# A change to a kernel

A Trainium2 kernel in raw Bass. Each change is traced through the code before it is run; then its result is given, and at the end why.

## The inputs

From the reference program:

~~~python
D_MODEL = 2048
BATCH = 1
SEQ = 256
DEPTH = 1
ATTN_WIDTH = D_MODEL // 2
HEAD_DIM_ATTN = 128
N_HEADS_ATTN = ATTN_WIDTH // HEAD_DIM_ATTN
DILATION_PATTERNS = ((128, 1), (512, 4), (2048, 16))
RET_WIDTH = D_MODEL // 2
N_HEADS_RET = 4
RET_V_DIM = RET_WIDTH // N_HEADS_RET
RET_QK_DIM = RET_V_DIM // 2
RET_CHUNK = 128
MIX_WIDTH = ATTN_WIDTH + RET_WIDTH
IN_SPLIT_SIZES = (ATTN_WIDTH, ATTN_WIDTH, ATTN_WIDTH, ATTN_WIDTH,
                  N_HEADS_RET * RET_QK_DIM, N_HEADS_RET * RET_QK_DIM, RET_WIDTH, RET_WIDTH)
IN_PROJ_WIDTH = sum(IN_SPLIT_SIZES)
IN_SPLIT_IDX = tuple(int(i) for i in np.cumsum(IN_SPLIT_SIZES)[:-1])
NORM_EPS = 1e-6
MASK_VALUE = -1e30
DEPTH_2 = 2
N_A = DEPTH_2 // 2
N_B = DEPTH_2 - N_A
A_QK_DIM = 128
A_V_DIM = 2 * A_QK_DIM
A_HEADS = D_MODEL // A_V_DIM
A_WIDTH = A_HEADS * A_V_DIM
B_HEAD_DIM = 128
B_HEADS = D_MODEL // B_HEAD_DIM
B_WIDTH = B_HEADS * B_HEAD_DIM
BLOCK = 128
NEG = -1e30
EPS = 1e-5
_drawn_inputs = setup_inputs
def setup_inputs(seed=0):
    out = dict(first_inputs(seed))
    for name, value in second_inputs(seed + 1).items():
        if name != "x":
            out[name + "_2"] = value
    return out
def setup_inputs(seed=0):
    import zlib
    import numpy as np
    out = dict(_drawn_inputs(seed))
    spreads = {}
    factors = {'norm_gain': 8.0,
     'b_ada': 3.62,
     'final_gain': 2.694,
     'b_mod_2': 5.839,
     'a_lam_k2_2': 8.0,
     'a_subln_g_2': 8.0,
     'kv_b_mod_2': 8.0}
    for name, (base, spread) in spreads.items():
        noise = np.random.default_rng([zlib.crc32(name.encode()), seed]).standard_normal(out[name].shape)
        drawn = base * np.exp(spread * noise) if base else spread * noise
        out[name] = __import__('jax').numpy.asarray(drawn.astype(out[name].dtype))
    for name, factor in factors.items():
        out[name] = (out[name] * factor).astype(out[name].dtype)
    return out
~~~

## The kernel

This version passes the check below. Parts that the changes do not touch are left out, as marked.

~~~python
import math
from contextlib import ExitStack
import numpy as np
import concourse.bass as bass
from concourse import mybir
F32 = mybir.dt.float32
F32R = mybir.dt.float32r
ALU = mybir.AluOpType
ACT = mybir.ActivationFunctionType
P = 128
D = 2048
SEQ = 256
TT = SEQ // P
KT = D // P
CHUNK = 512
STEP_KT = 2
STEPS = KT // STEP_KT
# ... lines 18 to 24 stand in the diff
RET_HEADS = 4
DIFF_HEADS = 8
FOX_HEADS = 16
# ... lines 28 to 45 left out
STEP_AT = [{h: s for s, h in enumerate(STEP_HALVES)}] + 2 * [{2 * s: s for s in range(1, 19)}]
# ... lines 47 to 75 left out
FRONT += [((q, kt), (q, kt + 1)) for q, kt in
          [(3, 0), (5, 0), (8, 0), (6, 0), (8, 2), (6, 2), (0, 2), (1, 2), (9, 0), (9, 2), (9, 4), (6, 4), (0, 4),
           (1, 4), (7, 0), (7, 2), (7, 4), (0, 6), (1, 6), (6, 6), (7, 6)]
          + [(q, kt) for q in (2, 4, 3, 5) for kt in (2, 4, 6)]
          + [(q, kt) for kt in (8, 10, 12, 14) for q in (2, 4, 3, 5)]
# ... lines 81 to 86 stand in the diff
LOW_AT.update({kt: ROW_AT[2 * kt + 1] + 2 for kt in range(8, KT)})
SHIFT_AT = {1: 3}
SHIFT_AT.update({kt: ROW_AT[2 * kt + 1] + (3 if kt < 8 else 2) for kt in range(2, KT)})
# ... lines 90 to 95 left out
WEIGHT_CHUNKS = sum(n for _, _, n, _ in WEIGHT_RUNS)
# ... lines 97 to 106 left out
def gemv_steps(pair):
    n = PAIR_TILES.get(pair, 0)
    first = HEAD_TILES + sum(k for p, k in PAIR_TILES.items() if p < pair)
    if pair == 4:
        return [(h, first + i) for i, h in enumerate((0, 1, 3, 4, 6, 9, 10))]
    begin, end = {3: (0, 16), 5: (0, 15), 8: (1, 9), 18: (1, 9), 22: (0, 7), 9: (6, 16), 19: (5, 16)}.get(pair, (1, 14))
    return [(begin + i * ((end - begin) / n), first + i) for i in range(n)]
def evac_at(pair):
    return 4 * (pair - sum(p < pair for p in UNIT_PAIRS))
def units_before(pair):
    return UNITS_OF_PAIR * sum(p < pair for p in UNIT_PAIRS)
# ... lines 118 to 123 left out
def rounds_at(pair, h):
# ... lines 125 to 127 left out
    if pair in TURN_ENDS and h == TURN_END_AT:
        return [(TURN_ENDS[pair], r) for r in range(GATED_ROUNDS, TURNS)]
# ... lines 130 to 195 left out
def two_blocks(nc, a, out):
# ... lines 197 to 217 left out
    HEAD_ROOTS = {key: n for n, key in enumerate(k for k in ROOTS if k[0] == "head")}
    ROOTS = {key: n for n, key in enumerate(ROOTS)}
    with ExitStack() as ctx:
# ... lines 221 to 224 left out
        def sem(name):
            return ctx.enter_context(nc.semaphore(name))
        resid = sb("resid", [P, TT, D])
        act_parts = sb("act_parts", [P, KT, 2, SEQ], F32R)
        act_hi, act_lo = act_parts[:, :, 0], act_parts[:, :, 1]
        with nc.sbuf_tensor("late_hi", [P, COVER - LEAD, STEP_KT, CHUNK], F32R) as late_hi, \
                nc.sbuf_tensor("rest_of_q_and_k", [P, (2 * TT - 1) * D], F32), \
                nc.sbuf_tensor("early_hi", [P, LEAD, STEP_KT, CHUNK], F32R) as early_hi:
            pass
        area = sb("area", [P, 3, TT, D])
        Q, K, V = 0, 1, 2
        heads = area[:].rearrange("p w t (u n) -> p w (t u) n", n=SEQ)
        w_hi = sb("w_hi", [P, LEAD, STEP_KT, CHUNK], F32R)
        with nc.sbuf_tensor("raw", [P, SLOTS, STEP_KT, CHUNK], F32) as raw:
            pass
        w_lo = sb("w_lo", [P, SLOTS, STEP_KT, CHUNK], F32R)
        gw = sb("gw", [P, GEMV_RING, D])
        c_act = sb("c_act", [P, D])
# ... lines 243 to 267 left out
        ident = sb("ident", [P, P])
# ... lines 269 to 275 left out
        side = sb("side", [P, 2, CHUNK])
        banks = [psum(f"bank{i}", [P, CHUNK]) for i in range(8)]
        acc_banks, t_bank, s_banks, o_bank = banks[0:4], banks[4], banks[5:7], banks[7]
        ident_landed = sem("ident_landed")
        vecs_landed = sem("vecs_landed")
        c_landed = [sem(f"c_landed{i}") for i in range(2)]
        decays_landed = sem("decays_landed")
        lambda_landed = sem("lambda_landed")
        forget_landed = sem("forget_landed")
        bias_first = sem("bias_first")
        x_landed = [sem(f"x_landed{tt}") for tt in range(TT)]
        raw_landed = [sem(f"raw_landed{i}") for i in range(SLOTS)]
        gw_landed = [sem(f"gw_landed{i}") for i in range(HEAD_RING)]
        rows_landed = sem("rows_landed")
        bias_landed = [sem(f"bias_landed{i}") for i in range(2)]
        stored = sem("stored")
        hi_ready = sem("hi_ready")
        lo_ready = sem("lo_ready")
        half_used = sem("half_used")
# ... lines 295 to 302 left out
        head_kept = sem("head_kept")
# ... lines 304 to 310 left out
        gemv_used = sem("gemv_used")
# ... lines 312 to 324 left out
        unit_kept = sem("unit_kept")
        dve_chain = sem("dve_chain")
        consts_ready = sem("consts_ready")
# ... lines 328 to 333 stand in the diff
        sigmoid_to_dve = sem("sigmoid_to_dve")
        lam_products = sem("lam_products")
        lam_exped = sem("lam_exped")
# ... lines 337 to 351 left out
        def spare(n):
            return probs[:, n % 3 * CHUNK:(n % 3 + 1) * CHUNK]
# ... lines 354 to 359 left out
            if isinstance(value, int) and value <= 0:
                return
            eng.wait_ge(s, value)
# ... lines 363 to 368 stand in the diff
            return decay_table(h + 1) if h + 1 < RET_HEADS else side[:, 1]
        def q_cols(layer, u):
# ... lines 371 to 373 left out
        def k_src(layer, u, tt):
            if is_ret(layer, u):
                c = q_cols(layer, u) + HEAD
                return area[:, Q, tt, c:c + HEAD]
            return area[:, K, tt, u * HEAD:(u + 1) * HEAD]
# ... lines 379 to 388 left out
        def blocks(layer):
            return ((0, 256), (256, 512)) if layer == 0 else ((0, 128), (128, 384))
        def row_of(v):
            return v.rearrange("(a n) -> a n", a=1).broadcast_to([P, v.shape[0]])
        def row_slot(g):
            return g % HEAD_RING if g < 3 * HEAD_RING else g % GEMV_RING
        def row_before(g):
            return next((f for f in range(g - 1, -1, -1) if row_slot(f) == row_slot(g)), None)
        def gemv_slot(g):
            i = row_slot(g)
            if i < GEMV_RING:
                dst = gw[:, i].rearrange("p (t n) -> p t n", t=TT)
            else:
                dst = area[:, (K, V)[i - GEMV_RING], :, 1024:2048]
            return dst, gw_landed[i], 16 * sum(row_slot(f) == i for f in range(g + 1))
        def mod_at(g):
            return (g % 2, g // 2) if g < HEAD_TILES else (g // KT, g % KT)
        ret_qk = area[:, Q, :, 1024:2048].rearrange("p t (h c e) -> p t c h e", c=2, e=HEAD)
        def part(q, tt):
            if q in (6, 7):
                return area[:, K, tt, 1024 + (q - 6) * CHUNK:1024 + (q - 5) * CHUNK]
            which, col = (V, 1024 + (q - 8) * CHUNK) if q >= 8 else (q // 2, q % 2 * CHUNK)
            return area[:, which, tt, col:col + CHUNK]
        def part_scale(q):
            return QK_SCALE if q in (0, 1, 7) else 1.0
        def turn_bank(m, r):
            return banks[4 + r % TURN_BANKS]
        def row_places(layer):
            return area[:, K, 1], area[:, Q, 1]
        def y_place(layer):
            return V if layer else Q
# ... lines 420 to 432 left out
        MOD_SRC = ([(a["t_ada"], D * i) for i in range(3)] + [(a["t_mod0"], D * i) for i in range(3)]
                   + [(a["t_kv_mod"], D * i) for i in range(2)] + [(a["t_mod1"], D * i) for i in range(3)])
        DECAY_LOADS, DECAY_LOADS_AT, BIAS_LOADS_AT = 4, 60, 56
        gate_rows = nc.dram_tensor("gate_rows", (3, D), F32, kind="Internal").ap()
        forget_sums = nc.dram_tensor("forget_sums", (FOX_HEADS, 384), F32, kind="Internal").ap()
# ... lines 438 to 446 stand in the diff
                            (side[:, 0], a["t_fwd"]), (side[:, 1], a["t_bwd"]))[n]
                sp.dma_start(dst, src).then_inc(decays_landed, 16)
            def load_step(row, j):
                sp.dma_start(raw[:, j % SLOTS].rearrange("p k n -> p (k n)"), w_steps[bass.ds(row, P), :]
# ... lines 451 to 457 stand in the diff
                load_step(k * P, k)
                if k == DECAY_LOADS_AT:
                    sp.wait_ge(head_lo, KT)
                if 0 <= k - DECAY_LOADS_AT < DECAY_LOADS:
                    decay_load(k - DECAY_LOADS_AT)
                if 0 <= k - BIAS_LOADS_AT < 2:
                    i = k - BIAS_LOADS_AT
                    sp.dma_start(bias[:, i], a["t_dil"][i]).then_inc(bias_first, 16)
            with sp.Fori(0, WEIGHT_CHUNKS) as i:
                for j in range(STEPS):
                    k = FRONT_STEPS + j
                    sp.wait_ge(half_used, i * STEPS + (k - SLOTS + 1))
                    load_step(i * (STEPS * P) + k * P, j)
            for n in range(2 * TT):
                tt, cols = n // 2, slice(n % 2 * D // 2, (n % 2 + 1) * D // 2)
                sp.wait_ge(resid_ready, 2 * TT + n + 1)
                sp.dma_start(out[0, tt * P:(tt + 1) * P, cols], resid[:, tt, cols]).then_inc(stored, 16)
            sp.wait_ge(stored, 16 * 2 * TT)
        @block.gpsimd
        def _(pool):
            pool.memset(minus_half[:], -0.5).then_inc(consts_ready, 1)
            def load(g):
                dst, landed, _ = gemv_slot(g)
                if row_before(g) is not None:
                    pool.wait_ge(gemv_used, row_before(g) + 1)
                if g == 3 * KT + GEMV_RING - 1:
                    pool.wait_ge(gemv_used, 3 * KT)
                    pool.dma_start(c_act[:], row_of(a["c_2"][0])).then_inc(c_landed[1], 16)
                b, k = mod_at(g)
                src, row = MOD_SRC[b]
                pool.dma_start(dst, src[row + k * P:row + (k + 1) * P].rearrange("p (t n) -> p t n", t=TT)
                               ).then_inc(landed, 16)
                if b - 1 in GATES and k == GEMV_RING - 1:
# ... lines 491 to 495 left out
            def inverse_root(key):
# ... lines 497 to 503 left out
                elif key[0] == "x":
                    pool.wait_ge(consts_ready, 1)
                    pool.wait_ge(x_squared, TT)
                    nc.gpsimd.tensor_scalar(mean_sq[:], square_sums[:], 1.0 / D, NORM_EPS,
# ... lines 508 to 523 left out
            def loads_after(pair):
                steps = gemv_steps(pair)
                for h in range(PAIR_STEPS):
                    if steps_of(pair, h):
                        layer, s = steps_of(pair, h)
                        if root_at(layer, s) is not None:
                            inverse_root(("head", layer, root_at(layer, s)))
                    for i, (at, g) in enumerate(steps):
                        if h <= at < h + 1 and g + GEMV_RING < MODS * KT:
                            if pair in NORM_PAIR and i == max(len(steps) - GEMV_RING, 0):
                                inverse_root(("norm", NORM_PAIR.index(pair), 0))
                                pool.wait_ge(raw_landed[LEAD - 1], 16 * (2 * pair + 3))
                            load(g + GEMV_RING)
                    if steps_of(pair, h):
                        layer, s = steps_of(pair, h)
                        if layer == 2 and 2 <= s + 1 < UNITS[2]:
                            mask_row(s + 1)
                if pair == ATTENTION_PAIR[2] - 1:
                    mask_row(0)
                    mask_row(1)
            pool.wait_ge(x_landed[0], 16)
# ... lines 545 to 551 stand in the diff
                loads_after(p)
                if p == max(PAIR_TILES):
                    store_gate(2)
                if p in NORM_PAIR:
                    inverse_root(("norm", NORM_PAIR.index(p), 1))
                if p == PAIRS - 1:
                    for tt in range(TT):
                        inverse_root(("norm", 2, tt))
# ... lines 560 to 576 stand in the diff
                        held = in_bank_before(n, q, later)
                        if held and held[1]:
                            pe.wait_ge(evacuated, 2 * (CLOSED[1].index(held[0]) + 1))
# ... lines 580 to 582 left out
                for i, (q, kt) in enumerate(FRONT[n]):
# ... lines 584 to 588 left out
                    for tt in range(TT):
                        dst = banks[2 * bank_of(q, later) + tt][:]
                        hi = act_hi[:, kt, tt * P:(tt + 1) * P]
                        lo = act_lo[:, kt, tt * P:(tt + 1) * P]
                        nc.tensor.matmul(dst, hi, w_hi[:, n % LEAD, i], start=(kt == first), stop=False)
                        nc.tensor.matmul(dst, hi, w_lo[:, n % SLOTS, i], start=False, stop=False)
                        last = nc.tensor.matmul(dst, lo, w_hi[:, n % LEAD, i], start=False, stop=(kt == stop - 1))
                last.then_inc(half_used, 1)
            def turn_round(m, src, r):
                wait(pe, turned_lo, TURNS * (m - 1) + (r - TURN_BANKS + 1 if r >= TURN_BANKS else 0))
                bank = turn_bank(m, r)
                for k in range(2):
                    for tt in range(TT):
                        kt = 2 * r + k
                        last = nc.tensor.transpose(bank[:, k * SEQ + tt * P:k * SEQ + (tt + 1) * P],
                                                   src[:, tt, kt * P:(kt + 1) * P], ident[:])
# ... lines 605 to 616 left out
            def unit_half(p, h):
# ... lines 618 to 625 left out
                for k in range(UNIT_KT):
                    kt = UNIT_KT * a + k
                    cols = slice(k * P, (k + 1) * P)
                    if kt == 0:
                        nc.tensor.matmul(bank[:], hi[:, cols], act_parts[:, kt].rearrange("p b t -> p (b t)"),
                                         start=True, stop=False)
                    last = nc.tensor.matmul(bank[:, 0:SEQ], lo[:, cols], act_hi[:, kt], start=False, stop=False)
                    if kt:
                        last = nc.tensor.matmul(bank[:], hi[:, cols], act_parts[:, kt].rearrange("p b t -> p (b t)"),
# ... lines 635 to 641 left out
            def tile_products(c, j, k, tt, w=None):
                kt = STEP_KT * j + k
                w = w_hi[:, j % LEAD] if w is None else w
                dst = acc_banks[2 * c + tt][:]
                hi = act_hi[:, kt, tt * P:(tt + 1) * P]
                lo = act_lo[:, kt, tt * P:(tt + 1) * P]
                nc.tensor.matmul(dst, hi, w[:, k], start=(kt == 0), stop=False)
                nc.tensor.matmul(dst, hi, w_lo[:, j % SLOTS, k], start=False, stop=False)
                return nc.tensor.matmul(dst, lo, w[:, k], start=False, stop=(kt == KT - 1))
# ... lines 651 to 686 left out
            def tile_round(m, i):
                tt, q = TILE_ROUNDS[i]
                wait(pe, turned_lo, TURNS * (m - 1) + (i - TURN_BANKS + 1 if i >= TURN_BANKS else 0))
                for k in range(4):
                    kt = 4 * q + k
                    last = nc.tensor.transpose(turn_bank(m, i)[:, k * P:(k + 1) * P],
                                               resid[:, tt, kt * P:(kt + 1) * P], ident[:])
                last.then_inc(turned, 1)
            def normed_pair(m, layer):
                p = TURN_PAIR[m]
                done = TURNS * (m - 1)
# ... lines 698 to 733 left out
                for h in range(COVER, PAIR_STEPS):
                    if h < STEPS:
                        pe.wait_ge(turned_hi, done + TURNS)
                        pe.wait_ge(turned_lo, done + TURNS)
                    half(p, h)
            def turn_rounds(p, h):
                for m, r in rounds_at(p, h):
# ... lines 741 to 751 left out
                    pe.wait_ge(gated, 8 * layer + TT * (2 * r * P // CHUNK + 1))
                    turn_round(m, area[:, y_place(layer)], r)
            def begun_pair(p):
                m = TURN_PAIR.index(p)
                for h in range(PAIR_STEPS):
                    if p in UNIT_PAIRS and h in (0, 2):
                        pe.wait_ge(turned_hi, TURNS * (m - 1) + (h + 2) * TURNS // 4)
                        pe.wait_ge(turned_lo, TURNS * (m - 1) + (h + 2) * TURNS // 4)
                    elif p not in UNIT_PAIRS and h < STEPS:
                        pe.wait_ge(turned_hi, TURNS * (m - 1) + h + 1)
                        pe.wait_ge(turned_lo, TURNS * (m - 1) + h + 1)
# ... lines 763 to 782 left out
            def scores_step(layer, s):
                units, u0 = UNITS[layer], UNIT0[layer]
                if layer == 0 and s < units:
# ... lines 786 to 789 left out
                    for tt in range(TT):
                        nc.tensor.transpose(t_bank[:, tt * P:(tt + 1) * P], area[:, Q, tt, c:c + HEAD], ident[:])
                    for tt in range(TT):
                        last = nc.tensor.transpose(t_bank[:, SEQ + tt * P:SEQ + (tt + 1) * P],
                                                   k_src(layer, u, tt), ident[:])
                    last.then_inc(t_ready, 1)
                if 0 <= s - 1 < units:
# ... lines 797 to 800 left out
                    else:
                        pe.wait_ge(unit_kept, FIRST_Q_UNIT[layer] + u + 1)
                        q, k = heads[:, Q, u], heads[:, K, u]
# ... lines 804 to 809 left out
                    else:
                        for tt, (c0, c1) in enumerate(blocks(layer)):
# ... lines 812 to 814 left out
            def values_step(layer, s):
                units, u0, o0 = UNITS[layer], UNIT0[layer], OUT0[layer]
                if has_probs(layer, s - 2):
# ... lines 818 to 824 left out
                    for tt, (c0, c1) in enumerate(blocks(layer)):
                        for j in range((c1 - c0) // P):
                            at = j * SEQ + tt * P if layer == 0 else (tt if j == 0 else 2) * P
                            last = nc.tensor.transpose(t_bank[:, at:at + P], src[:, c0 + j * P:c0 + (j + 1) * P],
                                                       ident[:])
                    last.then_inc(t_ready, 1)
                if 0 <= s - 3 < units and out_of(layer, s - 3) is not None:
# ... lines 832 to 845 left out
                    for tt in range(TT):
                        keys = TT if layer == 0 else tt + 1
                        for j in range(keys):
                            at = j * SEQ + tt * P if layer == 0 else (tt if j == 0 else 2) * P
                            last = nc.tensor.matmul(o_bank[:, tt * w:(tt + 1) * w], pt[:, at:at + P],
                                                    area[:, V, j, c:c + w], start=(j == 0), stop=(j == keys - 1))
                    last.then_inc(weighed, 1)
            def forget_scores():
                pe.wait_ge(forget_split, 2)
                pe.wait_ge(t_free, T[("forget_rows",)])
                dst = t_bank[0:FOX_HEADS, 0:SEQ]
                for kt in range(KT):
                    nc.tensor.matmul(dst, wf_hi[:, kt], act_hi[:, kt], start=(kt == 0), stop=False)
                    nc.tensor.matmul(dst, wf_lo[:, kt], act_hi[:, kt], start=False, stop=False)
                    last = nc.tensor.matmul(dst, wf_hi[:, kt], act_lo[:, kt], start=False, stop=(kt == KT - 1))
                last.then_inc(t_ready, 1)
            def forget_turn():
                pe.wait_ge(forget_copied, 1)
                pe.wait_ge(t_free, T[("forget",)])
                for tt in range(TT):
                    last = nc.tensor.transpose(t_bank[:, tt * FOX_HEADS:(tt + 1) * FOX_HEADS],
                                               side[0:FOX_HEADS, 0, tt * P:(tt + 1) * P],
                                               ident[0:FOX_HEADS, 0:FOX_HEADS])
# ... lines 869 to 904 left out
            attention_pair(26)
            begun_pair(27)
# ... lines 907 to 913 stand in the diff
                act.wait_ge(raw_landed[j % SLOTS], landed)
                wait(act, half_used, half + (1 - LEAD))
# ... lines 916 to 920 left out
            def decay_powers(n):
# ... lines 922 to 925 left out
                nc.scalar.activation(decay_table(n), side[:, 0], ACT.Exp, scale=decay[:, n:n + 1])
                nc.scalar.activation(decay_other(n), side[:, 1], ACT.Exp,
# ... lines 928 to 934 left out
            def silu_gate(layer):
                def copy_out(i, p0, c):
                    if p0 == GATE_PAIR[0]:
                        act.wait_ge(decay_used, RET_HEADS)
                    for tt in range(TT):
                        wait(act, gated, i * 4 + (8 * layer + 4 * (p0 - GATE_PAIR[layer]) + 2 * c + tt - 1))
                        nc.scalar.activation(side[:, tt], acc_banks[2 * c + tt][:], ACT.Silu).then_inc(evacuated, 1)
                return copy_out
            def split_early(p, h):
                act.wait_ge(raw_landed[h], 16 * (2 * p + 1))
                nc.scalar.copy(early_hi[:, h], raw[:, h]).then_inc(hi_ready, 1)
            def split_late(p, n):
                act.wait_ge(raw_landed[COVER + n], 16 * (2 * p + 2))
                nc.scalar.copy(late_hi[:, n], raw[:, COVER + n]).then_inc(hi_ready, 1)
            def square_chunk(n):
                act.wait_ge(summed, TT * (n + 1))
                for tt in range(TT):
                    wait(act, chunk_squared, TT * n + tt)
                    nc.scalar.activation(probs_t[:, 0], resid[:, tt, n * CHUNK:(n + 1) * CHUNK], ACT.Square,
                                         accum_out=chunk_squares[:, tt, n:n + 1]).then_inc(chunk_squared, 1)
            def tile_round(m, n, i, shift):
                tt, q = TILE_ROUNDS[i]
                layer = n - 1
                if i in BY_HALVES:
                    for n2 in range(2):
                        act.wait_ge(tile_shifted, 2 * (len(BY_HALVES) * layer + BY_HALVES.index(i)) + n2 + 1)
                        kt = 4 * q + 2 * n2
                        nc.scalar.copy(act_hi[:, kt:kt + 2, tt * P:(tt + 1) * P],
                                       side[:, tt, n2 * SEQ:(n2 + 1) * SEQ].rearrange("p (k t) -> p k t", k=2)
                                       ).then_inc(turned_hi if n2 else first_hi, 1)
                    return
                act.wait_ge(turned, TURNS * (m - 1) + i + 1)
                act_at = BY_ACT.index(i)
                if act_at >= 3:
                    act.wait_ge(turned_lo, TURNS * (m - 1) + BY_ACT[act_at - 3] + 1)
# ... lines 970 to 979 left out
            def turn_tiles(m, n, shift):
                act.wait_ge(scales_ready, n)
                def split(j):
                    k = PAIR_STEPS * TURN_PAIR[m] + j
                    act.wait_ge(raw_landed[j], 16 * (k // SLOTS + 1))
# ... lines 985 to 1000 left out
            def last_pair(p):
                for h in range(STEPS - LEAD):
                    chunk_halves(0, 2, 2 * p, [h + LEAD])
                for j in range(STEPS):
                    act.wait_ge(raw_landed[j], 16 * (2 * p + 2))
# ... lines 1006 to 1066 left out
            def plain_round(m, r):
                act.wait_ge(turned, TURNS * (m - 1) + r + 1)
                nc.scalar.copy(act_hi[:, 2 * r:2 * r + 2], banks[4 + r % TURN_BANKS][:].rearrange(
                    "p (k t) -> p k t", k=2)).then_inc(turned_hi, 1)
            def turn_round(m, n, r, shift):
                act.wait_ge(turned, TURNS * (m - 1) + r + 1)
# ... lines 1073 to 1078 left out
            def gate_rows_of(layer):
                act.wait_ge(weighed, OUT0[layer] + OUTS[layer])
                act.wait_ge(gate_stored, 16 * (layer + 1))
                act.dma_start(area[:, K, 0], row_of(gate_rows[layer])).then_inc(gate_landed, 16)
            def norm_rows(layer):
                gain, shift = row_places(layer)
                act.wait_ge(weighed, OUT0[layer] + OUTS[layer])
                act.dma_start(gain, row_of(a["final_gain"] if layer == 0 else a["ln_g_2"][layer - 1])
                              ).then_inc(rows_landed, 16)
                if layer:
                    act.dma_start(shift, row_of(a["ln_b_2"][layer - 1])).then_inc(rows_landed, 16)
# ... lines 1090 to 1096 left out
            def exp_step(layer, s):
                units, u0, o0 = UNITS[layer], UNIT0[layer], OUT0[layer]
                if 0 <= s - 1 < units and not is_ret(layer, s - 1):
# ... lines 1100 to 1106 left out
                    for tt, (c0, c1) in enumerate(blocks(layer)):
# ... lines 1108 to 1140 left out
            def load_row(u):
                act.wait_ge(forget_stored, 32)
                act.dma_start(forget_bias(u), row_of(forget_sums[u])).then_inc(row_landed[u % 2], 16)
            def sigmoid_exp(n, cols):
                act.wait_ge(sigmoid_to_act, 2 * n + 1)
                nc.scalar.activation(ls[:, 2, 0:cols], ls[:, 1, 0:cols], ACT.Exp).then_inc(sigmoid_to_dve, 1)
            def sigmoid_ln(n, cols):
                act.wait_ge(sigmoid_to_act, 2 * n + 2)
                nc.scalar.activation(ls[:, 4, 0:cols], ls[:, 3, 0:cols], ACT.Ln).then_inc(sigmoid_to_dve, 1)
            def lambda_loads():
                act.wait_ge(turned_lo, TURNS * 2)
                for n, name in enumerate(("a_lam_q1_2", "a_lam_q2_2", "a_lam_k1_2", "a_lam_k2_2")):
                    act.dma_start(probs[:, n * HEAD:(n + 1) * HEAD], row_of(a[name][0])).then_inc(lambda_landed, 16)
                act.dma_start(subln[:], row_of(a["a_subln_g_2"][0])).then_inc(lambda_landed, 16)
            def forget_loads():
                act.wait_ge(weighed, OUT0[1] + OUTS[1])
                act.dma_start(w_forget.rearrange("p k n -> p (k n)"), a["t_forget"]).then_inc(forget_landed, 16)
                act.dma_start(b_forget[:], row_of(a["kv_b_f_2"])).then_inc(forget_landed, 16)
                act.dma_start(neg_upto[:], a["t_neg_upto"]).then_inc(forget_landed, 16)
            def silu_of_c(n):
# ... lines 1161 to 1174 stand in the diff
                                     scale=scale, bias=shift).then_inc(head_hi, 1)
                wait(act, head_lo, kt - 1)
                nc.scalar.activation(side[:, kt % 2, 0:SEQ].rearrange("p (t n) -> p t n", t=TT), src, ACT.Identity,
                                     scale=scale, bias=shift).then_inc(head_shifted, 1)
            def head_step(n):
                split_high(n, n, 16 * (n // SLOTS + 1))
# ... lines 1181 to 1199 stand in the diff
            def front():
                for m in range(2, FRONT_STEPS + LEAD):
                    n = m - LEAD
# ... lines 1203 to 1208 left out
                    head_step(m)
# ... lines 1210 to 1212 left out
                    if at == C_AT:
                        silu_of_c(2)
# ... lines 1215 to 1219 left out
            def keep_at(which, first, scale=1.0, col=0):
                return keep(lambda i, p0, c, tt: area[:, which, tt, bass.ds(
                    i * (2 * CHUNK) + (col + (2 * (p0 - first) + c) * CHUNK), CHUNK)], scale)
# ... lines 1223 to 1231 left out
            pair(0, 9, keep_at(V, 9))
            pair(0, 10, keep_at(V, 9))
# ... lines 1234 to 1247 left out
            pair(0, 19, keep_at(V, 19))
            pair(0, 20, None)
            pair(0, 21, None)
            pair(0, 22, keep_at(V, 21))
# ... lines 1252 to 1262 left out
        def _(dve):
# ... lines 1264 to 1286 left out
            def gemv_step(g):
                b, k = mod_at(g)
                w, landed, count = gemv_slot(g)
                dve.wait_ge(silu_ready, 1 if b <= ADA_GATE else 2)
                dve.wait_ge(landed, count)
                nc.vector.tensor_tensor_reduce(out=w, in0=w, in1=c_act[:].rearrange("p (t n) -> p t n", t=TT),
                                               scale=1.0, scalar=0.0, op0=ALU.mult,
                                               op1=ALU.add, accum_out=products[:, b, k:k + 1]
                                               ).then_inc(gemv_used, 1)
            def head_finish(kt):
                dve.wait_ge(gemv_used, 2 * kt + 2)
# ... lines 1298 to 1305 left out
            def head_low(kt):
                dve.wait_ge(head_hi, kt + 1)
                dve.wait_ge(head_shifted, kt + 1)
# ... lines 1309 to 1315 stand in the diff
                dve.wait_ge(root_ready, 1)
                nc.vector.tensor_scalar(area[:, Q, 1], resid[:, 1], rstd[:, 1:2], None, ALU.mult
                                        ).then_inc(xhat_ready, 1)
# ... lines 1319 to 1328 left out
            def add_part(n):
                for q in closed_at(n, 1):
                    dve.wait_ge(half_used, n + 1)
                    dve.wait_ge(parted, 2 * (CLOSED[0].index(q) + 1))
                    for tt in range(TT):
                        dst, bank = part(q, tt), banks[2 * bank_of(q, 1) + tt][:]
                        first = part(q, tt)
                        if q in (6, 7):
                            dst = ret_qk[:, tt, q - 6]
                            first, bank = (a.rearrange("p (h e) -> p h e", e=HEAD) for a in (first, bank))
                        nc.vector.scalar_tensor_tensor(out=dst, in0=bank, scalar=part_scale(q), in1=first,
# ... lines 1340 to 1370 left out
            def finish_mod(b):
                dve.wait_ge(gemv_used, KT * (b + 1))
                nc.vector.tensor_tensor(mod[:, b], products[:, b], vecs[:, VEC_BIAS + KT * b:VEC_BIAS + KT * (b + 1)],
                                        ALU.add).then_inc(mod_ready, 1)
            def gate_y(layer):
                heads = ((4, 8, 10, 12), (2, 4, 6, 8), (4, 8, 12, 16))[layer]
                def take(i, p0, c):
                    p1 = p0 - GATE_PAIR[layer]
                    dve.wait_ge(finished, OUT0[layer] + heads[2 * p1 + c])
                    for tt in range(TT):
                        y = area[:, y_place(layer), tt, bass.ds(i * (2 * CHUNK) + (2 * p1 + c) * CHUNK, CHUNK)]
                        dve.wait_ge(evacuated, evac_at(p0) + 2 * c + tt + 1)
                        nc.vector.tensor_tensor(y, y, side[:, tt], ALU.mult).then_inc(gated, 1)
# ... lines 1384 to 1389 left out
            def chunk_cols(layer, p0, c):
                n = 2 * (p0 - OUT_PAIR[layer]) + c
                return slice(n * CHUNK, (n + 1) * CHUNK)
            def gate_chunk(layer, p0, c):
                dve.wait_ge(half_used, PAIR_STEPS * p0 + STEPS * (c + 1))
                dve.wait_ge(gate_landed, 16 * (layer + 1))
                for tt in range(TT):
                    nc.vector.tensor_tensor(side[:, tt], acc_banks[2 * c + tt][:],
                                            area[:, K, 0, chunk_cols(layer, p0, c)], ALU.mult).then_inc(evacuated, 1)
            def sum_chunk(layer, p0, c):
                n = 2 * (p0 - OUT_PAIR[layer]) + c
                cols = chunk_cols(layer, p0, c)
                for tt in range(TT):
                    x = resid[:, tt, cols]
                    dve.wait_ge(evacuated, evac_at(p0) + 2 * c + tt + 1)
                    nc.vector.scalar_tensor_tensor(out=x, in0=x, scalar=DN_ALPHA if layer else 1.0, in1=side[:, tt],
# ... lines 1406 to 1408 left out
                for tt in range(TT):
                    dve.wait_ge(summed, 8 * layer + 2 * n + tt + 1)
                    nc.vector.bn_stats(stats[:, tt, n], resid[:, tt, cols]).then_inc(measured, 1)
            def last_pair(p0):
                c = 1
                first_col = slice(D - 2 * CHUNK, D - CHUNK)
# ... lines 1415 to 1425 left out
                for tt in range(TT):
                    nc.vector.tensor_tensor(side[:, tt], acc_banks[tt][:], area[:, K, 0, first_col], ALU.mult
                                            ).then_inc(evacuated, 1)
                low(LEAD + 1)
                for tt in range(TT):
                    dve.wait_ge(evacuated, base + tt + 1)
                    nc.vector.scalar_tensor_tensor(out=resid[:, tt, first_col], in0=resid[:, tt, first_col],
                                                   scalar=DN_ALPHA, in1=side[:, tt], op0=ALU.mult, op1=ALU.add
                                                   ).then_inc(summed, 1)
                low(LEAD + 2)
                for tt in range(TT):
                    dve.wait_ge(summed, 8 * 2 + 4 + tt + 1)
                    nc.vector.bn_stats(stats[:, tt, 2], resid[:, tt, first_col]).then_inc(measured, 1)
                low(LEAD + 3)
                gain, shift = row_places(2)
                half_row = [slice(n * D // 2, (n + 1) * D // 2) for n in range(2)]
                cols = slice(D - CHUNK, D)
                for tt in range(TT):
# ... lines 1444 to 1447 left out
                    nc.vector.tensor_tensor(side[:, tt], acc_banks[2 * c + tt][:], area[:, K, 0, cols], ALU.mult
                                            ).then_inc(evacuated, 1)
                    dve.wait_ge(evacuated, evac_at(p0) + 2 * c + tt + 1)
                    nc.vector.scalar_tensor_tensor(out=resid[:, tt, cols], in0=resid[:, tt, cols], scalar=DN_ALPHA,
                                                   in1=side[:, tt], op0=ALU.mult, op1=ALU.add).then_inc(summed, 1)
                    dve.wait_ge(summed, 8 * 2 + 6 + tt + 1)
                    nc.vector.bn_stats(stats[:, tt, 3], resid[:, tt, cols]).then_inc(measured, 1)
# ... lines 1455 to 1459 left out
                    for x in half_row:
                        nc.vector.scalar_tensor_tensor(out=resid[:, tt, x], in0=resid[:, tt, x],
# ... lines 1462 to 1464 left out
                    for n, x in enumerate(half_row):
                        dve.wait_ge(normed, 4 * TT + 2 * tt + n + 1)
                        nc.vector.scalar_tensor_tensor(out=resid[:, tt, x], in0=resid[:, tt, x],
                                                       scalar=rstd[:, tt:tt + 1], in1=shift[:, x],
                                                       op0=ALU.mult, op1=ALU.add).then_inc(resid_ready, 1)
            def pair(p, take=None):
                gemv = gemv_steps(p)
                for h in range(PAIR_STEPS):
# ... lines 1473 to 1501 left out
                    if (p, h) == (FORGET_PAIR, FORGET_COPY):
                        dve.wait_ge(t_ready, T[("forget_rows",)] + 1)
                        for n, used in enumerate((forget_copied, t_free)):
                            cols = slice(n * P, (n + 1) * P)
# ... lines 1506 to 1541 left out
            def turn_round(m, n, r, shift):
                dve.wait_ge(turned_hi, TURNS * (m - 1) + r + 1)
# ... lines 1544 to 1558 left out
            def plain_round(m, r):
                dve.wait_ge(turned_hi, TURNS * (m - 1) + r + 1)
# ... lines 1561 to 1568 left out
            def norm_pair_end(layer, m, n, shift, scale):
                p0 = NORM_PAIR[layer]
                cols = slice(D - CHUNK, D)
# ... lines 1572 to 1581 left out
                def sum_tile(tt):
                    dve.wait_ge(evacuated, evac_at(p0) + 2 + tt + 1)
                    nc.vector.scalar_tensor_tensor(out=x[:, tt], in0=x[:, tt], scalar=DN_ALPHA if layer else 1.0,
                                                   in1=side[:, tt], op0=ALU.mult, op1=ALU.add).then_inc(summed, 1)
# ... lines 1586 to 1613 left out
                def shift_halves(i):
                    tt, q = TILE_ROUNDS[i]
                    dve.wait_ge(turned, TURNS * (m - 1) + i + 1)
# ... lines 1617 to 1624 left out
                def low_halves(i):
# ... lines 1626 to 1631 left out
                    dve.wait_ge(turned_hi, TURNS * (m - 1) + i + 1)
# ... lines 1633 to 1635 left out
                def low_round(i):
                    tt, q = TILE_ROUNDS[i]
                    dve.wait_ge(turned_hi, TURNS * (m - 1) + i + 1)
# ... lines 1639 to 1861 left out
        for i, (q, kt) in enumerate(units):
# ... lines 1863 to 1900 left out
~~~

## The check

Each version is built for the chip and then run in the instruction-level simulator with its race detector on. The run must end, and the outputs must be finite and agree with the reference within bounds. A version can fail by a data race, a semaphore race, a deadlock, NaN or inf, wrong values, a read of memory that it has not written, or a refusal by the build. The simulator fills memory that was never written with NaN and refuses most reads of bytes that still belong to an earlier tile. The race detector takes semaphore waits and drains, with what follows from them, as order. Queue order serves between TensorE's matmuls and transposes, except in the row-tile case below; on another engine it does not order a compute instruction's write after an earlier compute instruction's read, whatever the distance. It also counts as data races, when nothing orders them, two engines on one PSUM bank and 32-partition quadrant, reads included; two matmuls from different row tiles of one tiling mode into one bank and quadrant; and two Pool instructions in which different Q7 cores both read or both write the same 16 partitions, the cores being counted from each operand's start partition. A wait on an engine's compute instruction covers its earlier compute instructions. Most reads of SBUF or PSUM bytes last written under another tensor's name are refused, padding included.

## Change 1, to the kernel above

~~~diff
--- before.py
+++ after.py
@@ -18,7 +18,7 @@
 SLOTS = 8
 LEAD = 4
 GEMV_RING = 3
-HEAD_RING = 4
+HEAD_RING = 3
 TURN_BANKS = 4
 TURNS = KT // 2
 DIL_HEADS = 8
@@ -81,6 +81,7 @@
           + [(q, kt) for q in (0, 1, 8, 9, 6, 7) for kt in range(PARTED[q], KT, 2)]]
 FRONT_STEPS = len(FRONT)
 HEAD_LEAD, LEAD_STEPS = 6, 24
+WARM_FIRST, WARM_SECOND = 32, 12
 ROW_AT = {4: 4, 5: 5, 6: 6, 7: 7, 8: 9, 9: 10, 10: 12, 11: 13, 12: 15, 13: 16, 14: 18, 15: 20}
 ROW_AT.update({g: 22 + int((g - 16) * 1.65) for g in range(16, HEAD_TILES)})
 LOW_AT = {1: 2, 2: 6, 3: 8, 4: 12, 5: 14, 6: 18, 7: 21}
@@ -328,6 +329,8 @@
         forget_split = sem("forget_split")
         forget_copied = sem("forget_copied")
         silu_ready = sem("silu_ready")
+        ones_ready = sem("ones_ready")
+        c_spread = sem("c_spread")
         xhat_ready = sem("xhat_ready")
         scales_ready = sem("scales_ready")
         sigmoid_to_act = sem("sigmoid_to_act")
@@ -363,6 +366,7 @@
         def forget_bias(u):
             return bias[:].rearrange("p a n -> p (a n)")[:, u % 2 * 384:(u % 2 + 1) * 384]
         diagonal = bias[:, 1, CHUNK - P:CHUNK]
+        c_row, ones = area[0:1, V, 0], side[0:1, 0, 0:P]
         def decay_table(h):
             return area[:, K, h // 2, 1024 + (h % 2) * 512:1024 + (h % 2) * 512 + 512]
         def decay_other(h):
@@ -438,9 +442,12 @@
         block = ctx.enter_context(nc.Block())
         @block.sync
         def _(sp):
-            sp.dma_start(resid[:, 1], a["x"][0, P:2 * P]).then_inc(x_landed[1], 16)
-            sp.dma_start(c_act[:], row_of(a["c"][0])).then_inc(c_landed[0], 16)
+            sp.dma_start(c_row, a["c"]).then_inc(c_landed[0], 16)
+            for n in range(2):
+                cols = slice(n * D // 2, (n + 1) * D // 2)
+                sp.dma_start(resid[:, 1, cols], a["x"][0, P:2 * P, cols]).then_inc(x_landed[1], 16)
             sp.dma_start(vecs[:], a["t_vecs"]).then_inc(vecs_landed, 16)
+            sp.wait_ge(x_landed[1], 32)
             def decay_load(n):
                 dst, src = ((decay[:, 0:4], row_of(a["ret_decay_logit_f"][0])),
                             (decay[:, 4:8], row_of(a["ret_decay_logit_b"][0])),
@@ -451,7 +458,7 @@
                              ).then_inc(raw_landed[j % SLOTS], 16)
             for k in range(FRONT_STEPS):
                 if k == 2:
-                    sp.wait_ge(gw_landed[1], 16)
+                    sp.wait_ge(gw_landed[2], 16)
                 if k < LEAD_STEPS:
                     wait(sp, lo_ready, k - HEAD_LEAD + 1)
                 wait(sp, half_used, k - SLOTS + 1)
@@ -545,7 +552,7 @@
             load(0)
             load(1)
             inverse_root(("x",))
-            pool.wait_ge(raw_landed[1], 16)
+            pool.wait_ge(raw_landed[0], 16)
             for g in range(2, HEAD_TILES + GEMV_RING):
                 load(g)
             for p in range(FIRST_PAIR, PAIRS):
@@ -560,17 +567,30 @@
         @block.tensor
         def _(pe):
             def head():
+                pe.wait_ge(ones_ready, 1)
+                pe.wait_ge(c_landed[0], 16)
+                for n in range(4):
+                    nc.tensor.matmul(banks[4 + n][:], ones, c_row[:, n * CHUNK:(n + 1) * CHUNK], start=True, stop=True
+                                     ).then_inc(c_spread, 1)
                 pe.wait_ge(ident_landed, 16)
+                for n in range(WARM_FIRST):
+                    nc.tensor.transpose(banks[0][:, 0:P], ident[:], ident[:])
                 pe.wait_ge(xhat_ready, TT)
                 for r in range(TURNS):
+                    if r == 4:
+                        pe.wait_ge(silu_ready, 1)
                     for tt in range(TT):
                         for k in range(2):
                             kt = 2 * r + k
                             last = nc.tensor.transpose(banks[r][:, (2 * tt + k) * P:(2 * tt + k + 1) * P],
                                                        area[:, Q, tt, kt * P:(kt + 1) * P], ident[:])
                     last.then_inc(head_turned, 1)
-                pe.wait_ge(head_kept, TURNS)
+                pe.wait_ge(head_kept, 1)
+                for n in range(WARM_SECOND):
+                    nc.tensor.transpose(banks[0][:, 0:P], ident[:], ident[:])
             def front_step(n):
+                if n < 2:
+                    pe.wait_ge(head_kept, 4 * (n + 1))
                 for q, kt in FRONT[n]:
                     later = later_part(q, kt)
                     if kt == (PARTED[q] if later else 0):
@@ -907,7 +927,9 @@
             last_pair(PAIRS - 1)
         @block.scalar
         def _(act):
-            act.dma_start(resid[:, 0], a["x"][0, 0:P]).then_inc(x_landed[0], 16)
+            for n in range(2):
+                cols = slice(n * D // 2, (n + 1) * D // 2)
+                act.dma_start(resid[:, 0, cols], a["x"][0, 0:P, cols]).then_inc(x_landed[0], 16)
             act.dma_start(ident[:], a["t_ident"]).then_inc(ident_landed, 16)
             def split_high(half, j, landed):
                 b = j % LEAD
@@ -1161,14 +1183,21 @@
                 act.wait_ge(c_landed[n - 1], 16)
                 nc.scalar.activation(c_act[:], c_act[:], ACT.Silu).then_inc(silu_ready, 1)
             def head_x():
-                act.wait_ge(x_landed[0], 16)
+                def spread_silu(n):
+                    act.wait_ge(c_spread, n + 1)
+                    return nc.scalar.activation(c_act[:, n * CHUNK:(n + 1) * CHUNK], banks[4 + n][:], ACT.Silu)
+                spread_silu(0)
+                spread_silu(1)
+                act.wait_ge(x_landed[0], 32)
                 nc.scalar.activation(area[:, Q, 0], resid[:, 0], ACT.Square,
                                      accum_out=square_sums[:, 0:1]).then_inc(x_squared, 1)
-                silu_of_c(1)
+                spread_silu(2)
+                spread_silu(3).then_inc(silu_ready, 1)
                 act.wait_ge(root_ready, 1)
                 nc.scalar.activation(area[:, Q, 0], resid[:, 0], ACT.Copy, scale=rstd[:, 0:1]).then_inc(xhat_ready, 1)
             def head_kt(kt):
                 act.wait_ge(head_scaled, kt + 1)
+                act.wait_ge(head_kept, kt // 2 + 1)
                 src = area[:, Q, :, kt * P:(kt + 1) * P]
                 scale, shift = scales[:, 0, kt:kt + 1], mod[:, ADA_SHIFT, kt:kt + 1]
                 nc.scalar.activation(act_hi[:, kt].rearrange("p (t n) -> p t n", t=TT), src, ACT.Identity,
@@ -1181,19 +1210,20 @@
             act.wait_ge(consts_ready, 1)
             nc.scalar.activation(lam[:, 7:8], minus_half[:, 0:1], ACT.Silu)
             head_x()
-            head_step(0)
-            head_step(1)
-            for r in range(TURNS):
+            def head_keep(r):
                 act.wait_ge(head_turned, r + 1)
                 nc.scalar.copy(area[:, Q, :, 2 * r * P:2 * (r + 1) * P],
                                banks[r][:].rearrange("p (t n) -> p t n", t=TT)).then_inc(head_kept, 1)
-            act.wait_ge(head_kept, TURNS)
+            head_step(0)
+            for r in range(6):
+                head_keep(r)
             head_kt(0)
+            for r in range(6, TURNS):
+                head_keep(r)
+            head_step(1)
             def keep_part(n):
                 for q in closed_at(n, 0):
                     act.wait_ge(half_used, n + 1)
-                    if q == 6:
-                        act.wait_ge(gemv_used, 3 * HEAD_RING)
                     for tt in range(TT):
                         nc.scalar.activation(part(q, tt), banks[2 * bank_of(q, 0) + tt][:], ACT.Copy,
                                              scale=part_scale(q)).then_inc(parted, 1)
@@ -1309,7 +1339,8 @@
                 nc.vector.tensor_tensor(act_lo[:, kt], side[:, kt % 2, 0:SEQ], act_hi[:, kt].bitcast(F32),
                                         ALU.subtract).then_inc(head_lo, 1)
             def head():
-                dve.wait_ge(x_landed[1], 16)
+                nc.vector.memset(ones, 1.0).then_inc(ones_ready, 1)
+                dve.wait_ge(x_landed[1], 32)
                 nc.vector.tensor_tensor_reduce(out=area[:, Q, 1], in0=resid[:, 1], in1=resid[:, 1], scale=1.0,
                                                scalar=0.0, op0=ALU.mult, op1=ALU.add,
                                                accum_out=square_sums[:, 1:2]).then_inc(x_squared, 1)
~~~

### Trace

1. The diff, hunk by hunk:
   - `HEAD_RING` goes from 4 to 3, which affects `gw_landed`, `row_slot` and `gemv_slot`.
   - `WARM_FIRST, WARM_SECOND = 32, 12` are new counts.
   - Semaphores `ones_ready` and `c_spread` are new.
   - `c_row` is `area[0:1, V, 0]`, and `ones` is `side[0:1, 0, 0:P]`.
   - sp loads `c_row`, then `resid[:, 1]` in two halves on `x_landed[1]`, then vecs, and waits for 32. Its pacing wait at k == 2 moves to `gw_landed[2]`.
   - Pool's pacing wait moves to `raw_landed[0]`.
   - PE gains four matmuls into banks 4 to 7, warming transposes into bank 0, a `silu_ready` wait at r == 4 and split `head_kept` waits.
   - ACT loads `resid[:, 0]` in two halves on `x_landed[0]`.
   - `head_x` applies Silu from PSUM; `head_kt` waits on `head_kept`; `head_keep`, `head_kt(0)` and `head_step(1)` are reordered; the q == 6 wait goes.
   - DVE memsets `ones` and waits for 32 on `x_landed[1]`.

2. Ring of 3. `row_slot(g)` is g % 3 on both branches, so i is 0, 1 or 2 and `dst` is always `gw[:, i]`; three semaphores suffice. load(3) has `row_before(3)` = 0 and waits for `gemv_used` ≥ 1. The count for g = 3 is 16 * 2 = 32, and its DMA starts only after tile 0 was consumed. The K columns from 1024 are no longer a ring slot, so the removed `gemv_used, 3 * HEAD_RING` wait guarded bytes that no tile load now writes. Closed.

3. Pacing cycle? sp issues steps 0 and 1, then waits for `gw_landed[2]` ≥ 16. Pool issues load(2), which has no earlier row, after `raw_landed[0]` ≥ 16 from step 0. Before that, `inverse_root(("x",))` needs `x_squared` ≥ 2, from ACT and DVE. ACT's square needs `c_spread` ≥ 2 and `x_landed[0]` ≥ 32; PE needs `ones_ready` and `c_landed[0]`. None of these depends on sp's k == 2. No cycle here.

4. The broadcast of c. DVE writes `ones` under `side`, then `.then_inc(ones_ready, 1)`; the DMA writes `c_row` under `area`; PE waits for both. lhsT is [1, 128] and rhs is [1, 512], both F32 starting at partition 0, and the output is [128, 512] F32, exactly one 2 KiB bank. Each product is c times 1.0. ACT waits `c_spread, n + 1` before reading bank 4 + n and fills columns n*512 to (n+1)*512 of `c_act`. For n = 3 that is 1536 to 2048. The last Silu increments `silu_ready` once, the count that `silu_of_c(1)` gave. DVE's wait for 1 covers the earlier three. Operands are legal and bytes are written first.

5. Reuse of those bytes. Could `head_kt` overwrite `ones` or `keep_part` overwrite `c_row` during a matmul read? ACT has waited for `c_spread` ≥ 4 in `head_x`, and the later writes `side[:, kt % 2, 0:SEQ]` and `part(q, tt)` follow on ACT. Ordered.

6. PSUM. The transposes for r = 4 to 7 write banks 4 to 7 after `silu_ready` ≥ 1, hence after the four Silu reads. `WARM_FIRST` writes bank 0 on PE before r = 0 on the same queue. Twelve `WARM_SECOND` transposes write bank 0 after `head_kept` ≥ 1, so ACT's copy of bank 0 has ended. ACT may then be reading banks 1 to 7, which are different banks. `front_step(0)` waits for 4 copies and `front_step(1)` for 8. Safety of step 0 needs its tiles to lie in banks 0 to 3; `FRONT[0]` and `bank_of` are left out, so this is not decided here.

7. `head_kt` reads `area[:, Q, :, kt * P:...]`, written by ACT's own `head_keep(kt // 2)`. For kt = 0 it waits for 1, for kt = 7 for 4, for kt = 15 for 8. Each covers its copy. The in-place copy over x-hat columns waits `head_turned, r + 1`, so PE has read them.

8. ACT order: `head_step(0)`, six keeps, `head_kt(0)`, two keeps, `head_step(1)`. `head_kt(0)` waits for `head_scaled` ≥ 1 from DVE. If DVE needed the high half of step 1 before `head_finish(0)`, the two would wait for each other. The DVE calls around that point are left out, so no finding rests on it.

9. Split DMAs. `x_landed[1]` now totals 32; sp and DVE wait for 32. `x_landed[0]` now totals 32 from two DMAs issued back to back on ACT:
   `act.dma_start(resid[:, 0, cols], ...).then_inc(x_landed[0], 16)` for n = 0 and n = 1.
   ACT's own wait became 32. Does any other wait remain? Pool has `pool.wait_ge(x_landed[0], 16)` just before `load(0)`, and the Pool hunk starts below it and leaves it at 16.

10. Running that wait by hand: both halves are in flight with nothing between them. The Trainium skill's DMA page says a DMA's increments arrive from engines that finish independently, that completion is not FIFO per issuing engine, and that with two DMAs sharing a semaphore an intermediate value does not say which bytes landed. Thus 16 may be all of the first half, all of the second half, or parts of both. Formerly one DMA of 16 was the only source, so the wait was exact. Now different increments can meet it.

11. Does the ambiguity hurt data? Pool's next acts are load(0) and load(1) into fresh `gw` slots, and `inverse_root` waits on `x_squared`, which itself follows 32. No byte of `resid` is read on the strength of the 16, so no data race follows. The wait remains an ambiguous one, and the check counts ambiguous waits by themselves. It is met before any later instruction of Pool.

12. Comparison with other printed counts: `stored` is waited at its total of 64, `forget_stored` at 32, and a `raw_landed` slot is reloaded only after `half_used`. None is an intermediate value with two DMAs in flight, so these lines offer no counterexample.

13. Weighing. The broadcast, the banks and the ring close. The unseen bank map and DVE order leave small doubts about a bank conflict or a deadlock. The stale Pool wait for 16 on a semaphore with two concurrent increments of 16 stands on printed lines and comes at the start of Pool's program. The forecast is a semaphore race on `x_landed[0]`; the version passes only if two DMAs of one queue are taken as completing in order.

Verdict before the run: it fails with a semaphore race (chance of passing: 36 in 100).

### Result

The version failed with a semaphore race.

~~~text
SemaphoreRace: Pool (I-339) waits for semaphore $108 x_landed0 >= 16, which can be met by Activation (I-8659) (incremented it to 16) and also by Activation (I-8660) (incremented it to 32): on hardware the wait may pass after either.
~~~

## Trying a fix

Steps 9 and 10 of the trace found this fault: the message's Pool wait for `x_landed0` >= 16 stayed, while Activation's I-8659 and I-8660 raise that semaphore to 16 and 32. The repair needs the full count of both half loads, so the Pool wait becomes 32.

~~~diff
--- before.py
+++ after.py
@@ -549,5 +549,5 @@
                     mask_row(0)
                     mask_row(1)
-            pool.wait_ge(x_landed[0], 16)
+            pool.wait_ge(x_landed[0], 32)
             load(0)
             load(1)
~~~

Only the two half loads raise `x_landed[0]`, so 32 is exact and names both. They are issued first on ACT and wait for nothing from Pool, so the longer wait adds no cycle. The printed waits of ACT, sp and DVE on `x_landed` already ask for 32. What remains is a fault hidden behind this one, in the left-out bank map of the front or the left-out order of the DVE calls; passing is more likely than not. Chance of passing: 82 in 100.

The patched version passed the check.

The run confirms that the two-part count was the fault, and no second fault showed; the patched version was not run on a chip. The patch cures it: 32 is reached only when both halves have landed. `load(0)` again follows the landing of all of `resid[:, 0]`, as it did before the change. A semaphore for each half would also serve, and Pool could then wait for one half alone. "Only the two half loads raise `x_landed[0]`" holds on the printed lines; left-out lines were not seen.

## Why change 1 failed

The deciding rule: an increment that a wait does not count, but that can help to meet it in place of what it counts, must be ordered after the wait, or after the increments that the wait counts. Here the second half's increment was ordered after neither. Nothing on ACT stood between the two half loads, and neither of them waited for Pool. The Trainium skill's DMA page supports the rule, as step 10 says. Before the change one DMA was the only source on the printed lines, so 16 had one meaning.

On a chip (not run) an early pass of the wait would only start `load(0)` and `load(1)` sooner, into `gw` slots without an earlier row. Pool's `inverse_root(("x",))` waits for `x_squared`, which follows ACT's 32. On the printed lines only the checker objects.

The trace in hindsight. Steps 9 and 10 decided it, and they hold. Step 11 rightly found no bytes read on that wait.

Recounted: `row_slot` with both rings at 3 gives 0 to 2; load(3) waits for 1 and its landing count is 32; four Silu chunks of 512 fill 2048 columns; `head_kt` waits for 1, 4 and 8 at kt 0, 7 and 15.

Steps 6 and 8 left the bank map and the DVE order open on left-out lines. The patched version leaves those parts of the change as they were and passed, so neither doubt shows as a fault under the check.

To carry over. When one DMA is split into several on the same semaphore, look through every engine for waits on that semaphore; a wait left at the old count can be met by any part, where no order puts the other parts after the wait or after the part that it counts. The full total, a semaphore for each part, or such an order each makes the wait exact.
